# A change to a kernel

A Trainium2 kernel in raw Bass. Each change is traced through the code before it is run; then its result is given, and at the end why.

## The inputs

From the reference program:

~~~python
D_MODEL = 1024
BATCH = 1
SEQ = 512
DEPTH = 1
GRID_W = 64
CTX_LEN = 256
D_MIX = D_MODEL
GLA_WIDTH = D_MIX // 2
POOL_WIDTH = D_MIX - GLA_WIDTH
GLA_HEADS = 4
GLA_DV = GLA_WIDTH // GLA_HEADS
GLA_DK = GLA_DV // 2
GLA_QK = GLA_HEADS * GLA_DK
GATE_RANK = 16
GATE_NORMALIZER = 16.0
GLA_CHUNK = 64
POOL_GROUPS = 4
POOL_GC = POOL_WIDTH // POOL_GROUPS
POOL_WINDOWS = (2, 4, 8, 16)
N_EXPERTS = 32
TOP_K = 4
D_FF = D_MODEL
SWIGLU_LIMIT = 7.0
SWIGLU_ALPHA = 1.702
EXPERT_BLOCK = 128
N_MOD = 6
EPS = 1e-6
D_IN = 2 * GLA_QK + 2 * GLA_WIDTH + 2 * GATE_RANK + POOL_WIDTH
SPLIT_POINTS = (GLA_QK, 2 * GLA_QK, 2 * GLA_QK + GLA_WIDTH, 2 * GLA_QK + 2 * GLA_WIDTH,
                2 * GLA_QK + 2 * GLA_WIDTH + GATE_RANK, 2 * GLA_QK + 2 * GLA_WIDTH + 2 * GATE_RANK)
CHUNK = 64
D_MIX_2 = D_MODEL
N_GROUPS = 4
GW = D_MIX_2 // N_GROUPS
HEAD_DIM = 64
N_HEADS_GROUP = GW // HEAD_DIM
ATTN_LEFT_CHUNKS = 8
N_BAND = ATTN_LEFT_CHUNKS + 1
REL_CLIP = 256
NEG_INF = -1e30
def setup_inputs(seed=0):
    out = dict(first_inputs(seed))
    for name, value in second_inputs(seed + 1).items():
        if name != "x":
            out[name + "_2"] = value
    return out
def setup_inputs(seed=0):
    import zlib
    import numpy as np
    out = dict(_drawn_inputs(seed))
    spreads = {}
    factors = {'norm_mix_w': 3.553,
     'gla_norm_w': 6.421,
     'b_router': 20.713,
     'b_gu': 33.716,
     'b_down': 39.03,
     'attn_rel_bias_2': 2.909,
     'rwkv_w2_2': 4.448,
     'rwkv_a0_2': 2.799,
     'rwkv_ln_b_2': 5.35,
     'lru_ba_2': 64.0,
     'lru_bx_2': 41.637,
     'norm_mlp_w': 8.0}
    for name, (base, spread) in spreads.items():
        noise = np.random.default_rng([zlib.crc32(name.encode()), seed]).standard_normal(out[name].shape)
        drawn = base * np.exp(spread * noise) if base else spread * noise
        out[name] = __import__('jax').numpy.asarray(drawn.astype(out[name].dtype))
    for name, factor in factors.items():
        out[name] = (out[name] * factor).astype(out[name].dtype)
    return out
~~~

## The kernel

This version passes the check below. Parts that the changes do not touch are left out, as marked.

~~~python
from contextlib import ExitStack
import numpy as np
import concourse.bass as bass
from concourse import mybir
F32 = mybir.dt.float32
I32 = mybir.dt.int32
U32 = mybir.dt.uint32
BF16 = mybir.dt.bfloat16
ALU = mybir.AluOpType
ACT = mybir.ActivationFunctionType
AX_X = mybir.AxisListType.X
P = 128
# ... lines 13 to 107 left out
def scratch(k, slot, offset, *dims):
    lo = slot * SLOT + offset
    v = k.W[:, lo:lo + int(np.prod(dims))]
    if len(dims) == 1:
        return v
    names = "abcd"[:len(dims)]
    return v.rearrange(f"p ({' '.join(names)}) -> p {' '.join(names)}", **dict(zip(names, dims)))
# ... lines 115 to 121 left out
def phase_first(nc, k, a, moe, ex):
    ps = k.ps
    with ExitStack() as st:
        sem = lambda n: k.semaphore(n)
        sb = lambda n, s, d=F32: st.enter_context(nc.sbuf_tensor(n, s, d))
        slot = [scratch(k, s, 0, KD, 512) for s in range(3)] + [scratch(k, 3, 2048, KD, 512)]
        w_pool_in, w_r = scratch(k, 4, 2048, KD, 512), moe.parts[:, 1024:1280].rearrange("p (k n) -> p k n", k=KD)
        w_v = [scratch(k, 5, 2048, 4, 512), k.gate_rows[:].rearrange("p a n -> p (a n)").rearrange("p (k n) -> p k n", k=4)]
        flat_h = k.h[:].rearrange("p a b -> p (a b)")
        ctx = scratch(k, 3, 0, NT - TT, D)
        xt = [k.h[:, i, :] for i in range(TT)] + [ctx[:, i, :] for i in range(NT - TT)]
        v, qT = flat_h[:, 0:NT * 512].rearrange("p (i n) -> p i n", i=NT), flat_h[:, NT * 512:NT * 512 + 2 * T].rearrange("p (m n) -> p m n", m=2)
        cum, el = scratch(k, 3, 0, 4, TC), scratch(k, 3, 3072, 4, TC)
        em, ei = scratch(k, 4, 2048, 4, T), scratch(k, 5, 0, 4, T)
        gate_tok = scratch(k, 5, 2048, TT, 512)
# ... lines 137 to 141 left out
        S, S_ctx = k.turned[:, :].rearrange("p (n q c) -> p n q c", n=XCH, q=4), k.high[:, 0:1024].rearrange("p (s q c) -> p s q c", s=2, q=4)
# ... lines 143 to 152 left out
        poolT, rT, decay = late.rearrange("p (q t) -> p q t", q=4), moe.parts[:, 1280:1472], sb("decay", [P, 4, NCH])
        wp, wgk = k.high[:, 3072:3584].rearrange("p (q c) -> p q c", q=4), moe.parts[:, 0:512].rearrange("p (d c) -> p d c", d=2)
# ... lines 155 to 157 left out
        sig, narrow = sb("sigmoid_c", [P, 2 * KD]), moe.parts[:, 512:768].rearrange("p (k n) -> p k n", k=KD)
        modr, pick = moe.parts[:, 768:1024].rearrange("p (s n) -> p s n", s=2), moe.parts[:, 1536:2048].rearrange("p (q n) -> p q n", q=4)
        ms, rt = sb("ms", [P, NT]), sb("rt", [P, NT])
        oms = sb("o_ms", [P, TT, 4])
        strips = scratch(k, 4, 2048, 2, 4, KD, SUB)
        bias = scratch(k, 3, 0, 3 * D)[0:96, :]
        wr, wrs, shp = (late[:, 256 * i:256 * (i + 1)].rearrange("p (k e) -> p k e", k=KD) for i in range(3))
        ru, ones = late[:, 768:896], late[:, 896:1024]
        hot = late[:, 1024:1536].rearrange("p (i q e) -> p i q e", i=TT, q=TOPK)
        logits, M, R = (late[:, 1536 + P * i:1536 + P * (i + 1)].rearrange("p (i e) -> p i e", i=TT) for i in range(3))
        prod = kT_flat[:, 0:512].rearrange("p (i q e) -> p i q e", i=TT, q=TOPK)
# ... lines 169 to 171 left out
        br, base, shw, before = sb("b_router_sb", [P, E_]), sb("logit_base", [P, E_]), sb("shift_w", [P, E_]), sb("M_before", [P, 2, E_])
# ... lines 173 to 175 left out
        gaps, ssum, destf = sb("ex", [P, TT, TOPK]), sb("ssum", [P, TT]), sb("destf", [P, TT * TOPK])
        nb, nbi = sb("nb", [P, E_]), sb("nb_int", [P, E_], I32)
        dlo, dhi = (sb(n, [P, TT * TOPK], I32) for n in ("dest_lo", "dest_hi"))
        dlof, dhif = (sb(n, [P, TT * TOPK]) for n in ("dest_lo_f", "dest_hi_f"))
# ... lines 180 to 483 left out
        def _(pe):
# ... lines 485 to 772 left out
            for j in range(TT * TOPK):
# ... lines 774 to 778 left out
                pe.matmul(ps[2][:, 0:MAX_SUBS], lo_of(j), hi_of(j), start=j == 0, stop=j == TT * TOPK - 1).then_inc(slot_mm, 1)
        @block.vector
        def _(dve):
# ... lines 782 to 976 left out
            def choose(i):
# ... lines 978 to 984 left out
                link(dve.tensor_tensor(hot[:, i, :, :], iota[:, 0:E_].rearrange("p (o e) -> p o e", o=1).to_broadcast([P, TOPK, E_]),
                                       idxf[:, i, 0:TOPK].rearrange("p (q o) -> p q o", o=1).to_broadcast([P, TOPK, E_]), ALU.is_equal))
# ... lines 987 to 1038 left out
            for i in range(TT):
                last = dve.tensor_tensor(prod[:, i, :, :], hot[:, i, :, :], R[:, i:i + 1, :].to_broadcast([P, TOPK, E_]), ALU.mult)
# ... lines 1041 to 1048 left out
            for j in range(TT * TOPK):
                if j >= 8:
                    dve.wait_ge(slot_mm, j - 7)
                dve.tensor_scalar(lo_of(j).rearrange("p (c l) -> p c l", c=4), iota[:, 0:SUB].rearrange("p (o l) -> p o l", o=1).to_broadcast([P, 4, SUB]),
                                  dlof[:, j:j + 1], tok4[:, j // TOPK:j // TOPK + 1], ALU.is_equal, ALU.mult).then_inc(lod, 1)
# ... lines 1054 to 1057 left out
            dve.tensor_tensor(gaps[:], vals[:, :, 0:TOPK], vals[:, :, 0:1].to_broadcast([P, TT, TOPK]), ALU.subtract).then_inc(gapd, 1)
            link(dve.tensor_scalar(tabf[:, E_ + 1:E_ + 2], tabf[:, E_ - 1:E_], -1.0, None, ALU.add))
            dve.tensor_copy(moe.table[:], tabf[0:1, :]).then_inc(tab, 1)
            dve.wait_ge(slot_mm, TT * TOPK)
# ... lines 1062 to 1065 left out
            link(dve.tensor_tensor(moe.weights[:], gaps[:], ssum[:].rearrange("p (i o) -> p i o", o=1).to_broadcast([P, TT, TOPK]), ALU.mult))
# ... lines 1067 to 1096 left out
def program(nc, a, out):
    k = Kit(nc)
    with ExitStack() as top:
        gsb = lambda n, s, d=F32: top.enter_context(nc.sbuf_tensor(n, s, d))
        k.W = gsb("W", [P, SLOTS * SLOT])
# ... lines 1102 to 1110 left out
        with ExitStack() as moe:
# ... lines 1112 to 1117 left out
            m.dest = sb("dest", [P, TT, TOPK], I32)
            m.weights = sb("route_w", [P, TT, TOPK])
            m.parts = sb("bias_and_sel", [P, 3 * D // 2 + E_ * SUB // 2])
            m.bias = m.parts[0:96, 0:3 * D // 2].bitcast(BF16)
            m.sel = m.parts[0:96, 3 * D // 2:].bitcast(BF16)
# ... lines 1123 to 1134 left out
TOPK = 4
# ... lines 1136 to 1341 left out
            by_row = lambda t: t[:].rearrange("p (c x k) -> p c x k", c=4, k=2)
            wide = lambda i: k.modc[:, i, :, 0].rearrange("p (q o) -> p q o", o=1).to_broadcast([P, KD, SUB])
            def place_x(u, rows=xs):
                dve.wait_ge(x_in, u * 16 + 16)
                dve.transpose(xt[:].rearrange("p q t -> p (q t)"), xg[:]).then_inc(x_turn, 1)
                dve.wait_ge(x_turn, u + 1)
                dve.tensor_tensor(xmul[:], xt[:], wide(3), ALU.mult).then_inc(x_scaled, 1)
                dve.wait_ge(x_scaled, u + 1)
                dve.tensor_tensor(rows[:], xmul[:], wide(2), ALU.add).then_inc(x_ready, 1)
            dve.sem_inc(gated, 1)
            dve.sem_inc(upd, 1)
            for j in range(4):
                r = slice(SUB * j, SUB * (j + 1))
                dve.tensor_copy(g4[r, :], k.gate_rows[r, 1, 256 * j:256 * (j + 1)]).then_inc(g4_ready, 1)
            dve.wait_ge(g4_ready, 4)
            def sub_block(u, after):
                dve.wait_ge(gu_done, u + 1)
                dve.tensor_scalar(gate[:], gu_bank[:, 0:256], SWIGLU_LIMIT, None, ALU.min).then_inc(gated, 1)
                dve.tensor_scalar(up[:], gu_bank[:, 256:512], SWIGLU_LIMIT, -SWIGLU_LIMIT, ALU.min, ALU.max).then_inc(upd, 1)
                place_x(u + 1)
                dve.wait_ge(upd, u + 2)
                dve.wait_ge(gated, u + 2)
                dve.scalar_tensor_tensor(out=up[:], in0=up[:], scalar=1.0, in1=gate[:], op0=ALU.add, op1=ALU.mult).then_inc(prod, 1)
                dve.wait_ge(prod, u + 1)
                dve.wait_ge(sigd, u + 1)
                dve.tensor_tensor(hid[:].rearrange("p (c k x) -> p c x k", c=4, k=2), by_row(up), by_row(sig), ALU.mult).then_inc(hid_ready, 1)
                if after:
                    result(u - 1)
                dve.wait_ge(hid_ready, u + 1)
                dve.wait_ge(y_ready, u + 1)
                dve.transpose(hT[:].rearrange("p k t -> p (k t)"), hid[:]).then_inc(h_ready, 1)
            def result(u):
                dve.wait_ge(y_out, u * 64 + 64)
                dve.wait_ge(down_done, u + 1)
                dve.tensor_tensor(yb[:], down_bank[:, 0:256], g4[:], ALU.mult).then_inc(y_ready, 1)
            def hidden(first, u, bank, turned):
                dve.wait_ge(gu_done, u + 1)
                dve.tensor_scalar(gate[:], bank[:, 0:256], SWIGLU_LIMIT, None, ALU.min).then_inc(gated, 1)
                dve.tensor_scalar(up[:], bank[:, 256:512], SWIGLU_LIMIT, -SWIGLU_LIMIT, ALU.min, ALU.max).then_inc(upd, 1)
                dve.wait_ge(upd, u + 2)
                dve.wait_ge(gated, u + 2)
                dve.scalar_tensor_tensor(out=up[:], in0=up[:], scalar=1.0, in1=gate[:], op0=ALU.add, op1=ALU.mult).then_inc(prod, 1)
                dve.wait_ge(prod, u + 1)
                dve.wait_ge(sigd, u + 1)
                dve.tensor_tensor(hid[:].rearrange("p (c k x) -> p c x k", c=4, k=2), by_row(up), by_row(sig), ALU.mult).then_inc(hid_ready, 1)
                dve.wait_ge(hid_ready, u + 1)
                dve.wait_ge(y_ready, first + 1)
                dve.transpose(turned[:].rearrange("p k t -> p (k t)"), hid[:]).then_inc(h_ready, 1)
            def results(u):
                dve.wait_ge(y_out, u * 64 + 64)
                dve.wait_ge(down_done, u + 1)
                dve.tensor_tensor(yb[:], down_bank[:, 0:256], g4[:], ALU.mult).then_inc(y_ready, 1)
                dve.wait_ge(down_done, u + 2)
                dve.tensor_tensor(yb_2, down_bank_2[:, 0:256], g4[:], ALU.mult).then_inc(y_ready, 1)
            place_x(0)
            start = dve.value_load(m.table[0:1, 1:2], min_val=2, max_val=MAX_SUBS - 2)
            with dve.Fori(0, start, 2) as i:
                u = dve.snap(i)
                place_x(u + 1, xs_2)
                hidden(u, u, gu_bank, hT)
                hidden(u, u + 1, gu_bank_2, hT_2)
                place_x(u + 2)
                results(u)
            sub_block(start, False)
            first = dve.value_load(m.table[0:1, LAST:LAST + 1], min_val=2 * LAST, max_val=MAX_SUBS - 2)
            with dve.Fori(start + 1, first) as i:
                sub_block(dve.snap(i), True)
            place_x(first + 1, xs_2)
            result(dve.value_load(m.table[0:1, E_ + 1:E_ + 2], min_val=2 * LAST - 1, max_val=MAX_SUBS - 3))
            end = total(dve)
            with dve.Fori(first, end, 2) as i:
                u = dve.snap(i)
                hidden(u, u, gu_bank, hT)
                hidden(u, u + 1, gu_bank_2, hT_2)
                place_x(u + 2)
                place_x(u + 3, xs_2)
                results(u)
def phase_combine(nc, k, a, w, m, hT):
    ps = k.ps
    with ExitStack() as st:
# ... lines 1422 to 1432 stand in the diff
        diag = sb("c_diag", [P, 2, P])
        got = [sem(f"got_{b}") for b in range(NB)]
        added, gain, vch, sq, means, sd, rec, diags, tr, ev_a, ev_v, kept = (sem(n) for n in (
            "added", "gained", "vch", "c_sq", "c_means", "c_sd", "c_rec", "c_diags", "c_tr", "c_ev_a", "c_ev_v", "x_kept"))
        wdiags, summed, joined = sem("c_wdiags"), sem("c_summed"), sem("c_joined")
        block = st.enter_context(nc.Block())
        VR = VEC["norm_mix_pre_2"]
        tile = lambda i: slice(i * P, (i + 1) * P)
        @block.sync
        def _(sp):
            sp.wait_ge(added, count(TT * TOPK - 3, False))
            sp.wait_ge(summed, count(TT * TOPK - 3, True))
            for c in (3, 2, 4, 5):
                n = w.first["in2"] + c
                sp.dma_start(w.tile(n), w.jobs[n][0]).then_inc(w.loaded[w.slot[n]], 16)
        @block.gpsimd
        def _(pool):
            for j in range(TT * TOPK):
                if j >= NB:
                    pool.wait_ge(summed if on_pe(j - NB) else added, count(j - NB, on_pe(j - NB)))
                pool.indirect_dma_start(rows[:, j % NB, :], None, m.y, bass.IndirectOffsetOnAxis(ap=m.dest[:, j // TOPK, j % TOPK:j % TOPK + 1], axis=0)).then_inc(got[j % NB], 16)
        @block.vector
        def _(dve):
            link = linker(dve, vch)
            def add(i, q):
                j = i * TOPK + q
                dve.wait_ge(got[j % NB], 16 * (j // NB + 1))
                if q:
                    dve.wait_ge(added, count(j - 1, False))
                dve.scalar_tensor_tensor(out=k.h[:, i, :], in0=rows[:, j % NB, :], scalar=m.weights[:, i, q:q + 1], in1=k.h[:, i, :], op0=ALU.mult, op1=ALU.add).then_inc(added, 1)
            def mean(i):
                dve.wait_ge(sq, 2 * i + 2)
                link(dve.tensor_scalar(root[:, i, 0:1], ms[:, i, 0:1], 1.0 / D, EPS, ALU.mult, ALU.add))
                link(dve.tensor_scalar(eps_v[:, i:i + 1], root[:, i, 0:1], EPS, None, ALU.mult))
                dve.tensor_scalar(root[:, i, 1:2], ms[:, i, 1:2], 1.0 / D, eps_v[:, i:i + 1], ALU.mult, ALU.add).then_inc(means, 1)
            def scales(i):
                dve.wait_ge(sd, i + 1)
                dve.reciprocal(root[:, i, :], root[:, i, :]).then_inc(rec, 1)
                dve.wait_ge(rec, i + 1)
                if i >= 2:
                    dve.wait_ge(tr, 2 * (i - 1))
                dve.tensor_scalar(diag[:, i % 2, :], k.ident[:], root[:, i, 1:2], None, ALU.mult).then_inc(diags, 1)
            def join(i):
                dve.wait_ge(summed, count(i * TOPK + 3, True))
                for s in range(2):
                    c = slice(512 * s, 512 * s + 512)
                    dve.tensor_tensor(k.h[:, i, c], k.h[:, i, c], ps[2 * i + s][:], ALU.add).then_inc(joined, 1)
            for z, i in enumerate(ON_PE):
                for q in range(TOPK):
                    dve.tensor_scalar(wdiag[:, z, q, :], k.ident[:], m.weights[:, i, q:q + 1], None, ALU.mult).then_inc(wdiags, 1)
            for i in range(TT):
                if i in ON_PE:
                    if i:
                        mean(i - 1)
                        scales(i - 1)
                    join(i)
                else:
                    add(i, 0)
                    if i:
                        mean(i - 1)
                    add(i, 1)
                    if i:
                        scales(i - 1)
                    add(i, 2)
                    add(i, 3)
                dve.wait_ge(joined, 2 * sum(1 for n in ON_PE if n <= i))
                dve.wait_ge(added, count(4 * i + 3, False))
                dve.tensor_tensor(gained[:, i, :], k.h[:, i, :], fw, ALU.mult).then_inc(gain, 1)
            mean(TT - 1)
            scales(TT - 1)
            dve.wait_ge(tr, 2 * TT)
            pre = k.vec[:, VR + 4:VR + 8].rearrange("p (q o) -> p q o", o=1).to_broadcast([P, 4, P])
            dve.tensor_tensor(hT[:, 4:8, tile(TT - 1)], ps[7][:].rearrange("p (q t) -> p q t", q=4), pre, ALU.mult).then_inc(ev_v, 1)
            dve.wait_ge(ev_v, 1)
        @block.tensor
        def _(pe):
            def sums(i):
                for q in range(TOPK):
                    j = i * TOPK + q
                    pe.wait_ge(got[j % NB], 16 * (j // NB + 1))
                    pe.wait_ge(wdiags, TOPK * ON_PE.index(i) + q + 1)
                    for s in range(2):
                        last = pe.matmul(ps[2 * i + s][:], wdiag[:, ON_PE.index(i), q, :], rows[:, j % NB, 512 * s:512 * s + 512], start=q == 0, stop=q == TOPK - 1)
                    last.then_inc(summed, 1)
            for i in range(TT):
                if i + 1 in ON_PE:
# ... lines 1519 to 1525 left out
        def _(act):
            def squares(i):
                act.wait_ge(joined, 2 * sum(1 for n in ON_PE if n <= i))
# ... lines 1529 to 1566 left out
class Mix:
    def __init__(self, nc, k, stack, room, mixT, hT):
# ... lines 1569 to 1580 left out
        W = lambda slot, i: scratch(k, slot, 1024 * i, 2, T)
# ... lines 1582 to 1603 left out
        self.PQ = scratch(k, 5, 2048, TT, 4, P)
# ... lines 1605 to 1609 left out
        self.Ark, self.vt, self.S = pairs(self.gd), tokens(self.fb), states(self.qb)
# ... lines 1611 to 2627 left out
class Up:
# ... lines 2629 to 2633 left out
    def __init__(self, nc, k, w, st, hT, hid, out2):
# ... lines 2635 to 2637 left out
        self.t1, self.t2, self.t4 = scratch(k, 0, 3072, 4, 256), scratch(k, 1, 3072, 4, 256), sb("up_t4", [P, 4, 256])[:]
# ... lines 2639 to 2645 left out
    def sums(self, j):
        return (scratch(self.k, j % 2, 1024 * f, 4, 256) for f in range(3))
# ... lines 2648 to 2940 left out
~~~

## The check

Each version is built for the chip and then run in the instruction-level simulator with its race detector on. The run must end, and the outputs must be finite and agree with the reference within bounds. A version can fail by a data race, a semaphore race, a deadlock, NaN or inf, wrong values, a read of memory that it has not written, or a refusal by the build. The simulator fills memory that was never written with NaN and refuses most reads of bytes that still belong to an earlier tile. The race detector takes semaphore waits and drains, with what follows from them, as order. Queue order serves between TensorE's matmuls and transposes, except in the row-tile case below; on another engine it does not order a compute instruction's write after an earlier compute instruction's read, whatever the distance. It also counts as data races, when nothing orders them, two engines on one PSUM bank and 32-partition quadrant, reads included; two matmuls from different row tiles of one tiling mode into one bank and quadrant; and two Pool instructions in which different Q7 cores both read or both write the same 16 partitions, the cores being counted from each operand's start partition. A wait on an engine's compute instruction covers its earlier compute instructions. Most reads of SBUF or PSUM bytes last written under another tensor's name are refused, padding included.

## Change 1, to the kernel above

~~~diff
--- before.py
+++ after.py
@@ -1422,11 +1422,11 @@
         sem = lambda n: k.semaphore(n)
         sb = lambda n, s, d=F32: st.enter_context(nc.sbuf_tensor(n, s, d))
         NB = 6
-        ON_PE = (1, 2)
+        ON_PE = (1, 2, 3)
         on_pe = lambda j: j // TOPK in ON_PE
         count = lambda j, pe: sum(1 for n in range(j + 1) if on_pe(n) == pe)
         rows = k.high[:, 0:NB * D].rearrange("p (b n) -> p b n", b=NB)
-        wdiag = scratch(k, 0, 0, len(ON_PE), TOPK, P)
+        wdiag = m.parts[:, 0:len(ON_PE) * TOPK * P].rearrange("p (z q t) -> p z q t", q=TOPK, t=P)
         gained = k.high[:, NB * D:(NB + TT) * D].rearrange("p (i n) -> p i n", i=TT)
         fw, junk = k.gate_rows[:, 0, :], k.high[:, 11 * D:12 * D]
         ms, root, eps_v = sb("c_ms", [P, TT, 2]), sb("c_root", [P, TT, 2]), sb("c_eps_v", [P, TT])
~~~

### Trace

1. The diff. Hunk 1: `ON_PE` grows from (1, 2) to (1, 2, 3), which affects `on_pe`, `count`, `sums`, `join`, the row recycling waits, banks `ps[2*i+s]`, and semaphores `wdiags`, `summed`, `added`, `joined`. Hunk 2: `wdiag` moves from slot 0 of `k.W` to columns of `m.parts`.

2. Does the new view fit? It needs 3 * 4 * 128 = 1536 float32 columns. `m.parts` is `[P, 3 * D // 2 + E_ * SUB // 2]`, with 3 * 1024 / 2 = 1536 columns before the `m.sel` part. The view covers exactly the `m.bias` columns on all 128 partitions. The rearrange gives z = 3, q = 4, t = 128. Bounds close.

3. Who else owns those bytes? `m.bias` is a bitcast of the same tensor for the expert phase, and `phase_first` uses `moe.parts` too. The combine phase opens its own Block and the printed lines there read only `m.dest`, `m.weights` and `m.y` from m. The tensor name is unchanged. DVE writes every 128 by 128 diagonal in full before PE reads it. The order against the expert phase rests on the Block boundary, whose code is not printed; other reused buffers, such as `k.high` and `k.W`, cross that boundary as well.

4. `wdiags`: z = 0, 1, 2 with q = 0..3 gives 12 increments. `sums(1)` waits 1..4, `sums(2)` 5..8, `sums(3)` 9..12. Each wait matches its own diagonal.

5. Row recycling. The non-PE rows are j = 0..3, so `added` ends at 4; `summed` ends at 12. Pool at j = 6 waits `added` >= 1, at j = 9 `added` >= 4, at j = 10 `summed` >= 1 (row 4), at j = 12 `summed` >= 3 (row 6), and at j = 15 `summed` >= 6 (row 9). Each is exactly the consumer of the buffer's old row. `last.then_inc(summed, 1)` sits on the second matmul; the Trainium skill's TensorE page states that MATMULs complete in program order, so both halves are covered.

6. Do the `got` waits stay unambiguous? Row 12 uses `got[0]` >= 48, row 15 `got[3]` >= 48. A new gather on a buffer is issued only after its old row was consumed, hence after the old wait was met. Two gathers of one buffer are never in flight together.

7. SP previously waited `added` >= 6 and `summed` >= 8, which meant every diagonal read was over. Now it waits `added` >= 4 and `summed` >= 10. Could a weight load overwrite slot 0 while rows 14 and 15 still need diagonals? The diagonals have left `k.W`, so that hazard is gone. Rows up to 13 are consumed at the wait, as before; rows 14 and 15 were also outstanding before.

8. Deadlock, by hand. DVE: tile 0 adds, then `mean(0)`, `scales(0)`, `join(1)` on `summed` >= 4, and so on to `mean(2)`, `scales(2)` with `tr` >= 2, `join(3)` on `summed` >= 12. PE, from `if i + 1 in ON_PE`, reaches tile 3's sums in the i = 2 trip; the body is left out. `sums(3)` needs rows 12..15, freed by rows 6..9, summed earlier on PE. `scales(2)` needs tile 0's transposes. `join(3)` needs no transpose of tile 2 or 3. The last `scales(3)` needs `tr` >= 4. No cycle appears.

9. Tail counts. At i = 3, `joined` >= 6 matches three joins of two increments, and `added` >= count(15, False) = 4. The visible ACT wait in `squares(3)` is also `joined` >= 6. `join(3)` adds both 512-column halves to `k.h`, replacing the adds with the same sum.

10. PSUM. Tile 3 now sums in `ps[6]` and `ps[7]`, one full bank each. Does an earlier tile's transpose sit there, still being evacuated? The bank choice stands in left-out lines. The only printed evacuation is tile 3's second half from `ps[7]`, equal to 2 * 3 + 1. Tiles 1 and 2 already sum in 2..5. If transposes follow 2i + s, tile 3's transposes come after `join(3)` on DVE, whose later `diags` increment covers the bank reads. A mapping that alternates 0, 1 and 6, 7 would race with tile 1's evacuation, but no printed line shows it.

11. Weighing: sizes, counts and recycling close. The riskiest new access is `sums(3)` into banks 6 and 7; `join`'s wait on `summed` >= 12 closes the read side, and the printed `ps[7]` for tile 3 fits a mapping by tile. The forecast is a pass, with the unseen transpose banks as the remaining risk.

Verdict before the run: it passes the check (chance of passing: 80 in 100).

### Result

The version passed the check. It also gave the right result on a Trainium2 chip.

## Why change 1 passed

A near version failed with a data race:

~~~text
RaceCondition: Single-core race (core 0)
WRITE(W) without proper synchronization with prior op READ(W) which is PE instruction #6935, but this WRITE is only synchronized with PE instructions through #6933. The current op is SDMA packets on HWDGE queue of SP (qSPDynamicHW) engines 0,1,2,3,4,5,6,7,8,9,10,11,12,13,14,15 (#461 on engine 0).
Prior Instruction I-10482 :  PE Matmult out=[dt.float32@ps7_set:[[512, 128], [1, 512]]] in=[dt.float32@W_high_set+2560:[[12288, 128], [1, 512]], dt.float32@W_set+1280:[[24576, 128], [1, 128]]] start_tensor_calc=False stop_tensor_calc=False tile_size=(128, 128) tile_position=(0, 0)  update:S[c_summed_166]++1
[cut]
~~~

From that version to this one:

~~~diff
--- before.py
+++ after.py
@@ -1427,5 +1427,5 @@
         count = lambda j, pe: sum(1 for n in range(j + 1) if on_pe(n) == pe)
         rows = k.high[:, 0:NB * D].rearrange("p (b n) -> p b n", b=NB)
-        wdiag = scratch(k, 0, 0, len(ON_PE), TOPK, P)
+        wdiag = m.parts[:, 0:len(ON_PE) * TOPK * P].rearrange("p (z q t) -> p z q t", q=TOPK, t=P)
         gained = k.high[:, NB * D:(NB + TT) * D].rearrange("p (i n) -> p i n", i=TT)
         fw, junk = k.gate_rows[:, 0, :], k.high[:, 11 * D:12 * D]
~~~

The place that could most easily break is the early weight load in the SP block. It waits for `added` >= count(13, False) and `summed` >= count(13, True), then issues DMAs into `w.tile(n)`. With `ON_PE = (1, 2, 3)` these values are 4 and 10, so the matmuls of rows 14 and 15 may still be running. They read the diagonals of tile 3.

The near version kept `wdiag = scratch(k, 0, 0, len(ON_PE), TOPK, P)`. Its message names that read: `W_set+1280` is diagonal 10 of 128 columns, so z = 2, q = 2, row 14. `W_high_set+2560` is row buffer 2, second half, and the output is `ps7`. The DMA write is ordered only through PE #6933, while the read is #6935. That fits a wait for row 13, with two matmuls per row.

The line that puts `wdiag` in `m.parts[:, 0:len(ON_PE) * TOPK * P]` takes these reads out of `k.W`. The 1536 columns are exactly the part before `m.sel`. In the earlier kernel the same wait meant `summed` >= 8, all of the PE rows then, so slot 0 was free.

The deciding rule, an ordering wait between a read and a later overwrite by DMA, comes from the message and the code.

The trace in hindsight. The forecast was right. Step 7 decided it: it recounted the SP wait from 6 and 8 to 4 and 10, asked whether a load could overwrite diagonals that rows 14 and 15 still need, and closed this with the move out of `k.W`. The near version's message shows that very race. Step 10 rested on left-out lines for the transpose banks, and step 3 on the unprinted Block boundary; the result settles both doubts for the simulator, and the chip gave the right result too. Step 8 also relied on the left-out PE loop body, and the run ended.

To carry over. When more work moves to another engine, recount each wait that released a buffer against the new set of readers, and check whether operands of the last rows lie where a later DMA writes.
